# A change to a kernel

A Trainium2 kernel in raw Bass. Each change is traced through the code before it is run; then its result is given, and at the end why.

## The inputs

From the reference program:

~~~python
D_MODEL = 1024
BATCH = 1
SEQ = 1024
DEPTH = 2
N_MIXERS = 2
EPS = 1e-6
A_HEADS = 8
A_HEAD_DIM = D_MODEL // A_HEADS
A_KEY_DIM = A_HEADS * A_HEAD_DIM
A_VAL_DIM = A_HEADS * A_HEAD_DIM
A_QKV_DIM = 2 * A_KEY_DIM + A_VAL_DIM
A_IN_DIM = A_QKV_DIM + A_VAL_DIM + 2 * A_HEADS
CONV_WIDTH = 4
CHUNK = 64
B_HEADS = 8
B_HEAD_DIM = D_MODEL // B_HEADS
B_WIDTH = B_HEADS * B_HEAD_DIM
B_IN_DIM = 4 * B_WIDTH
Q_BLOCK = 128
N_A_LAYERS = (DEPTH + 1) // 2
N_B_LAYERS = DEPTH // 2
kernel_name = 'hybrid_gated_deltanet_stick_breaking'
_drawn_inputs = setup_inputs
def setup_inputs(seed: int = 0) -> dict:
    key = jax.random.key(seed)
    ks = jax.random.split(key, 14)
    f32 = jnp.float32
    x = jax.random.normal(ks[0], (BATCH, SEQ, D_MODEL), f32)
    norm_w = 1.0 + 0.02 * jax.random.normal(ks[1], (DEPTH, D_MODEL), f32)
    a_w_in = jax.random.normal(ks[2], (N_A_LAYERS, D_MODEL, A_IN_DIM), f32) * D_MODEL ** -0.5
    a_conv_w = jax.random.normal(ks[3], (N_A_LAYERS, CONV_WIDTH, A_QKV_DIM), f32) * CONV_WIDTH ** -0.5
    a_a_log = jnp.log(jax.random.uniform(ks[4], (N_A_LAYERS, A_HEADS), f32, 1.0, 16.0))
    dt = jnp.exp(jax.random.uniform(ks[5], (N_A_LAYERS, A_HEADS), f32, np.log(1e-3), np.log(1e-1)))
    a_dt_bias = dt + jnp.log(-jnp.expm1(-dt))
    a_o_norm = 1.0 + 0.02 * jax.random.normal(ks[6], (N_A_LAYERS, A_HEAD_DIM), f32)
    a_w_out = jax.random.normal(ks[7], (N_A_LAYERS, A_VAL_DIM, D_MODEL), f32) * A_VAL_DIM ** -0.5
    b_w_in = jax.random.normal(ks[8], (N_B_LAYERS, D_MODEL, B_IN_DIM), f32) * D_MODEL ** -0.5
    b_w_out = jax.random.normal(ks[9], (N_B_LAYERS, B_WIDTH, D_MODEL), f32) * B_WIDTH ** -0.5
    final_norm_w = 1.0 + 0.02 * jax.random.normal(ks[10], (D_MODEL,), f32)
    return {'x': x, 'norm_w': norm_w, 'a_w_in': a_w_in, 'a_conv_w': a_conv_w, 'a_a_log': a_a_log,
            'a_dt_bias': a_dt_bias, 'a_o_norm': a_o_norm, 'a_w_out': a_w_out,
            'b_w_in': b_w_in, 'b_w_out': b_w_out, 'final_norm_w': final_norm_w}
def setup_inputs(seed=0):
    import zlib
    import numpy as np
    out = dict(_drawn_inputs(seed))
    spreads = {}
    factors = {}
    for name, (base, spread) in spreads.items():
        noise = np.random.default_rng([zlib.crc32(name.encode()), seed]).standard_normal(out[name].shape)
        drawn = base * np.exp(spread * noise) if base else spread * noise
        out[name] = __import__('jax').numpy.asarray(drawn.astype(out[name].dtype))
    for name, factor in factors.items():
        out[name] = (out[name] * factor).astype(out[name].dtype)
    return out
~~~

## The kernel

This version passes the check below. Parts that the changes do not touch are left out, as marked.

~~~python
from contextlib import ExitStack
from math import log
import concourse.bass as bass
from concourse import mybir
ALU = mybir.AluOpType
ACT = mybir.ActivationFunctionType
F32 = mybir.dt.float32
F32R = mybir.dt.float32r
P = 128
D = 1024
T = 1024
KB = D // P
NC = T // P
H = 8
# ... lines 15 to 46 left out
    def __init__(self, handle, per, credit=0):
        self.handle, self.per, self.credit = handle, per, credit
    def wait(self, eng, rnd, n):
        eng.wait_ge(self.handle, (rnd + self.credit) * self.per + n)
def build(nc, x, norm_w, a_w_in, a_conv_w, a_a_log, a_dt_bias, a_o_norm, a_w_out,
          b_w_in, b_w_out, final_norm_w, out):
    V, A, G, PE = nc.vector, nc.scalar, nc.gpsimd, nc.tensor
# ... lines 54 to 62 left out
    with ExitStack() as ctx:
        def sb(name, shape, dt=F32, stack=ctx):
            return stack.enter_context(nc.sbuf_tensor(name, shape, dt))
        def sem(name):
            return ctx.enter_context(nc.semaphore(name))
        psum = ctx.enter_context(nc.psum_tensor("psum", [P, 8, HALF], F32))
# ... lines 69 to 83 left out
        ident = sb("ident", [P, P])
# ... lines 85 to 90 left out
        NORM_COL, ONORM_COL = 96, 120
# ... lines 92 to 109 left out
        def sd(name, shape):
            return sb(name, shape, stack=delta_mem)
        conv = late
        kT = sd("kT", [P, 2, NC, P])
        qT = sd("qT", [P, 2, NC, P])
        decT = sd("decT", [P, 2, NC, P])
        invT = sd("invT", [P, 2, NC, P])
        k_tail = sd("k_tail", [P, NC, P])
        v_beta = sd("v_beta", [P, NC, P])
        low_mem = ExitStack()
        dec = sb("dec", [P, NC, P], stack=low_mem)
# ... lines 121 to 123 left out
        sumT = sb("sumT", [P, 2, NC, P], F32R, sums_mem)
        sums_mem.close()
        Lb = sd("Lb", [P, 2, 4, P])
        inv = sd("inv", [P, 2, 4, P])
# ... lines 128 to 130 left out
        inv_first = sd("inv_first", [P, 2, 4, SIDE])
        raw = sd("raw", [P, 2, 3 + T])
        z_s = sd("z_s", [P, T])
        o_nrm = sd("o_nrm", [P, HALF])
        o_sq = sd("o_sq", [P, HALF])
        o_gated = sd("o_gated", [P, HALF])
        sq_hi = sb("sq_hi", [P, 2, T], F32R, delta_mem)
# ... lines 138 to 143 stand in the diff
        v_new = sd("v_new", [P, P])
        state = sd("state", [P, 2, P])
        ones_r = sb("ones_r", [P, P], F32R, delta_mem)
        upto = sd("upto", [P, P])
        after = sb("after", [P, P], F32R, delta_mem)
        level = sd("level", [P, LEVELS, P])
        own_block = sd("own_block", [P, BLOCKS])
        own_col = sd("own_col", [P, SMALL])
        small_L = sd("small_L", [P, NC, SMALL])
        small_T = sd("small_T", [P, NC, SMALL])
        terms = sd("terms", [P, NC, SMALL])
# ... lines 155 to 157 left out
        def flat(t):
            return t.rearrange("p a b -> p (a b)")
        def flat4(t):
            return t[:, :, :, :].rearrange("p a b c -> p (a b c)")
        gtmp = flat(k_tail[:, 0:2, :]).rearrange("p (i n h) -> p i n h", i=4, n=NC)
        eg = flat4(inv)
        row_L = flat4(Xs)[:, 0:2 * NC * SMALL].rearrange("p (a n c) -> p a n c", a=2, n=NC)
        sq_kq = (flat(dec[:, :, :]), flat4(Xs))
# ... lines 166 to 192 left out
        def sig(name, per, credit=0):
            return Signal(sem(name), per, credit)
# ... lines 195 to 216 left out
        gate_pe, gate_dve, gate_act = sem("gate_pe"), sem("gate_dve"), sem("gate_act")
# ... lines 218 to 228 left out
        sq_ready = sig("sq_ready", 2)
        sq_hi_done, sq_lo_done = sig("sq_hi_done", 2), sig("sq_lo_done", 2)
        sum_in = sig("sum_in", 2)
        sums_ready = sig("sums_ready", 2)
# ... lines 233 to 239 stand in the diff
        gram_done = sig("gram_done", 4)
        qg_done = sig("qg_done", 1)
        tok_ready = sig("tok_ready", 4)
        tok_done = sig("tok_done", 4)
        lb_done = [sig(f"lb_done{g}", LEVELS) for g in range(2)]
# ... lines 245 to 296 left out
        TAIL = [("out", cb) for cb in range(KB)] + [("again", cb) for cb in range(2, KB)]
        SEQ += TAIL
        NUMBER = {key: n for n, key in enumerate(SEQ)}
# ... lines 300 to 345 left out
        def split_hi(key):
# ... lines 347 to 354 left out
            A.activation(hi_tiles(key), raw_tiles(key), ACT.Copy).then_inc(hi_done, 1)
        def split_lo(key):
            G.wait_ge(hi_done, NUMBER[key] + 1)
            G.tensor_tensor(lo_tiles(key), raw_tiles(key), hi_tiles(key).bitcast(F32),
                            ALU.subtract).then_inc(lo_done, 1)
# ... lines 360 to 432 left out
        def factor_hi(f):
# ... lines 434 to 442 left out
            A.activation(ring(w_hi, f), left(f), ACT.Copy).then_inc(s_hi, 1)
        def factor_sums(p):
# ... lines 445 to 450 left out
            G.tensor_tensor(w_sum[:, 1], w_sum[:, 0], raw[:, 0, low], ALU.subtract).then_inc(s_made, 1)
            G.tensor_tensor(raw[:, 1, low], raw[:, 0, low], raw[:, 1, low], ALU.subtract).then_inc(s_made, 1)
        def factor_lo(f):
            G.wait_ge(s_hi, f + 1)
            G.tensor_tensor(ring(w_lo, f), left(f), ring(w_hi, f).bitcast(F32), ALU.subtract).then_inc(s_lo, 1)
            if f >= 4 and ORDER[(f - 4) % 7] == "p2":
                G.wait_ge(s_lo, f + 1)
                G.tensor_tensor(left(f), left(f), w_sum[:, 1], ALU.subtract).then_inc(s_made, 1)
# ... lines 459 to 517 left out
        def tail_group(key):
            PE.wait_ge(lo_done, NUMBER["out", key[1]] + 1)
            PE.wait_ge(proj_taken, FIRST["out", 0] + (1, 3)[key[1] - 2] if key in TAIL[2:4] else FIRST[key] - 1)
            tail_products(key, FIRST[key], half_range(int(key[0] == "again")), range(KB)).then_inc(proj_ready, 1)
        SECOND_BANKS = (3, 5)
# ... lines 523 to 525 left out
        def second_block(half, first, last):
            if first == 0 and last > 0:
                PE.wait_ge(lo_done, NUMBER["out", 1] + 1)
            for k in range(first, last):
                for part in range(3):
                    mm = PE.matmul(psum[:, SECOND_BANKS[half]], (w_hi, w_hi, w_lo)[part][:, buffer(("out", 1)), k],
                                   (u_hi, u_lo, u_hi)[part][:, k, half_range(half)],
# ... lines 533 to 561 left out
        def ended(t, s):
            blocks, first, last = fill_range(t, s)
            ends = []
            for key in blocks:
                size = 6 * heads_of(key)
                for half, end in enumerate((size - 3 if key in BY_K else size // 2, size)):
                    if first < end <= last:
                        ends.append((key, half))
                first, last = first - size, last - size
# ... lines 571 to 576 stand in the diff
            return view.rearrange("p n (b t s) -> p n b t s", t=2, s=SMALL << (l - 1))[:, :, :, side]
        def packed(view, l):
            return view.rearrange("p n (b s) -> p n b s", s=SMALL << (l - 1))
        def changed_rows(l):
            return P - (SMALL << (l - 1))
        def half_range(half):
            return slice(half * HALF, (half + 1) * HALF)
# ... lines 584 to 591 left out
        Q_BLOCKS = list(range(NC - 1, -1, -1))
# ... lines 593 to 595 left out
        def half_of(tensor, half):
            return tensor[:, 4 * half:4 * half + 4, :]
        def bank(n, blocks=4):
            return psum[:, n, 0:blocks * P].rearrange("p (a b) -> p a b", a=blocks)
        def banks(n):
            return psum[:, n:n + 2, :].rearrange("p a b -> p (a b)")
        ACT_HOME = (2, 5)
        def turned(cb):
            return banks(2 + 2 * (cb % 3))
# ... lines 605 to 607 left out
        gate_bank = banks(2).rearrange("p (n c) -> p n c", n=NC)
# ... lines 609 to 611 left out
        def _(sp):
# ... lines 613 to 639 left out
            def store_o(t, half):
                sp.wait_ge(oa_lo, 2 * t + half + 1)
                sp.dma_start(o_rows[t, :, :, half_range(half)], o_part_a[:, :, :].bitcast(F32)).then_inc(o_out[half], 16)
# ... lines 643 to 659 left out
            for k in range(EARLY):
                sp.wait_ge(u_free, k + 1)
                for i, part in enumerate((u_hi, u_lo)):
# ... lines 663 to 666 left out
            norm_done.wait(sp, H - 1, 2)
# ... lines 668 to 673 left out
            def load_pair(p):
# ... lines 675 to 681 left out
                for i, col in enumerate(((0, D), (3 * D, 2 * D))[p % 2]):
                    sp.dma_start(raw_of(p)[:, i], wb_v[:, :, col + h * P:col + (h + 1) * P]).then_inc(pair_in[p % 2], 16)
            def store_b(h, part_no):
                half = 1 - part_no
                sp.wait_ge(bo_lo, 2 * h + part_no + 1)
                sp.dma_start(b_rows[h][:, :, half_range(half)], o_part[:, :, half_range(half)].bitcast(F32)).then_inc(b_out[half], 16)
            def load_b(k):
                for half in range(2):
                    sp.wait_ge(b_out[half], 16 * (k + 1))
                for i, part in enumerate((u_lo, u_hi)):
# ... lines 692 to 736 left out
        def _(pool):
# ... lines 738 to 741 left out
            G.memset(ident[:, :], 0.0).then_inc(consts, 1)
            select(ident[:, :], 0, 1, [[-1, P]], ALU.not_equal, 1.0, 1)
# ... lines 744 to 788 left out
            G.tensor_copy(after[:, :], after_f).then_inc(masks_done, 1)
            G.tensor_copy(ones_r[:, :], ones[:, :]).then_inc(masks_done, 1)
            def decay_sums(h, n):
# ... lines 792 to 794 left out
                G.tensor_tensor(sumT[:, n], upto[:, :].unsqueeze(1).broadcast_to((P, NC, P)),
                                g_parts[:, n].bitcast(F32)[:, h, :].unsqueeze(2).broadcast_to((P, NC, P)),
                                ALU.mult).then_inc(sum_in.handle, 1)
            def level_mask(h, l, g):
# ... lines 799 to 804 left out
                if l == 0:
                    G.tensor_tensor(Lb[:, g], half_of(dec, g), level[:, l:l + 1].broadcast_to((P, 4, P)), ALU.mult
                                    ).then_inc(lb_done[g].handle, 1)
                else:
                    mask = columns(level[:, l:l + 1], l, 0)
                    G.tensor_tensor(packed(Lb[:, g, :, 0:SIDE], l), columns(half_of(dec, g), l, 0),
                                    mask.broadcast_to((P, 4, *mask.shape[2:])), ALU.mult
# ... lines 812 to 818 stand in the diff
                for l, at in enumerate((5, 6, LEVEL_AT[1] + 1, LEVEL_AT[2] + 1)):
                    if s == at:
                        for g in range(2):
                            level_mask(h, l, g)
                if s >= SLOTS - 2 and h + 1 < H:
# ... lines 824 to 841 left out
            def add_b_squares():
                for cb in range(1, KB):
# ... lines 844 to 846 left out
                    r = half_range(0)
                    G.tensor_tensor(acc[:, r], acc[:, r], sq[:, cb % 2, r], ALU.add).then_inc(b_acc, 1)
            def input_lo(name, first=0, last=HALF_KB):
                for j in range(first, last):
                    pool.wait_ge(ub_hi, HI_ORDER.index((name, j)) + 1)
                    src = b12[:, j] if name == "p4" else right(o_raw, t_raw, name, j)
                    G.tensor_tensor(right(u_lo, t_lo, name, j), src, right(u_hi, t_hi, name, j).bitcast(F32),
                                    ALU.subtract).then_inc(ub_lo_pool, 1)
# ... lines 855 to 893 left out
        def _(act):
# ... lines 895 to 899 left out
            def input_hi(name, j):
                dst, src, scale = right(u_hi, t_hi, name, j), right(o_raw, t_raw, name, j), 1.0
                if name in ("p1", "p2", "p3"):
# ... lines 903 to 905 left out
                    src = xT(cb)[:, half_range(1 if name == "p3" else 0)]
                    scale = cols[:, NORM_COL + KB + cb:NORM_COL + KB + cb + 1]
# ... lines 908 to 915 left out
                A.activation(dst, src, ACT.Copy, scale=scale).then_inc(ub_hi, 1)
            def scaled_b12(j):
                A.activation(b12[:, j], xT(j)[:, half_range(1)], ACT.Copy,
                             scale=cols[:, NORM_COL + KB + j:NORM_COL + KB + j + 1]).then_inc(b12_done, 1)
            def b_square(cb):
                r = half_range(0)
# ... lines 922 to 924 left out
            def b_square_late(cb):
# ... lines 926 to 929 left out
                A.activation(late_square(cb), xT(cb)[:, half_range(1)], ACT.Square).then_inc(b_sq, 1)
            def u_upper(cb):
                act.wait_ge(xt_ready, cb + 1)
                A.activation(u_hi[:, cb, :], turned(cb), ACT.Copy, scale=cols[:, NORM_COL + cb:NORM_COL + cb + 1]
                             ).then_inc(u_hi_done, 1)
            def inverse_rms(rnd):
                act.wait_ge(nsum_ready, rnd + 1)
                A.activation(rsb[:, :], banks(2), ACT.Ln, bias=eps_d[:, 0:1], scale=1.0 / D).then_inc(nln_done, 1)
                act.wait_ge(nln_done, rnd + 1)
                A.activation(rsb[:, :], rsb[:, :], ACT.Exp, scale=-0.5).then_inc(nrs_done, 1)
            def output_upper(h, part_no):
                t = half_range(1 - part_no)
                bo_done.wait(act, h, part_no + 1)
                A.activation(o_part[:, 1, t], o_row[:, 0, t], ACT.Copy).then_inc(bo_hi, 1)
            def take(key, half, dst):
                act.wait_ge(proj_ready, FIRST[key] + half + 1)
                A.activation(dst, psum[:, half], ACT.Copy).then_inc(proj_taken, 1)
            A.preload_act_table_set(LN_EXP)
            act.wait_ge(cols_done, 1)
            for cb in range(KB):
                u_upper(cb)
                square(0, cb)
                if cb in ACT_HOME:
                    A.activation(xT(cb), turned(cb), ACT.Copy).then_inc(xt_act, 1)
# ... lines 954 to 958 left out
            for half in range(2):
                take("gate", half, gate_T[:, half_range(half)])
# ... lines 961 to 965 left out
            A.activation(gtmp[:, 0], logits[:, :, 0:H], ACT.Exp, scale=-1.0).then_inc(gate_act, 1)
            act.wait_ge(row_in, 32)
            A.activation(row_a[:, 2], row_a[:, 0], ACT.Exp).then_inc(gate_act, 1)
            act.wait_ge(gate_dve, 3)
            A.activation(gtmp[:, 2], gtmp[:, 1], ACT.Abs).then_inc(gate_act, 1)
            act.wait_ge(gate_act, 3)
            A.activation(gtmp[:, 2], gtmp[:, 2], ACT.Exp, scale=-1.0).then_inc(gate_act, 1)
            act.wait_ge(gate_act, 4)
            A.activation(gtmp[:, 2], gtmp[:, 2], ACT.Ln, bias=1.0).then_inc(gate_act, 1)
            act.wait_ge(gate_dve, GATE_RAW)
            A.activation(g_parts[:, 0], graw[:, :, :], ACT.Copy).then_inc(graw_hi, 1)
            act.wait_ge(gate_pe, 4)
            gsum = [psum[:, 4, 64 * i:64 * i + 64].rearrange("p (h n) -> p h n", h=H) for i in range(3)]
            A.activation(gtmp[:, 0].rearrange("p n h -> p (n h)").rearrange("p (h n) -> p h n", h=H),
# ... lines 980 to 985 stand in the diff
                        if n == 0:
                            lb_done[g].wait(act, h - 1, LEVELS)
                        else:
                            inv_mm[g].wait(act, h - 1, INV_MM)
# ... lines 990 to 992 left out
                A.activation(sq_hi[:, n], sq_kq[n], ACT.Copy).then_inc(sq_hi_done.handle, 1)
# ... lines 994 to 1008 left out
            def norm_scale(t, half):
                osum_ready.wait(act, t, half + 1)
                A.activation(o_rs[:, :], psum[:, 5 if half == 0 else 2], ACT.Ln, bias=eps_d[:, 0:1], scale=1.0 / P
                             ).then_inc(oln_done.handle, 1)
                oln_done.wait(act, t, half + 1)
                A.activation(o_rs[:, :], o_rs[:, :], ACT.Exp, scale=-0.5).then_inc(ors_ready.handle, 1)
# ... lines 1015 to 1021 left out
            def late_hi(t, half):
                og_done.wait(act, t, half + 1)
                A.activation(u_hi[:, t, half_range(half)], o_raw[:, t, half_range(half)], ACT.Copy
                             ).then_inc(ol_hi, 1)
            def stored_hi(t, half):
# ... lines 1027 to 1031 left out
                A.activation(o_part_a[:, 0], o_gated[:, :], ACT.Copy).then_inc(oa_hi, 1)
            def recur(t, s):
                n = s // 3
                if s % 3 == 1:
                    vn_ready.wait(act, t, n + 1)
                    A.activation(v_new[:, :], psum[:, 2, P:2 * P], ACT.Copy).then_inc(vn_done.handle, 1)
# ... lines 1038 to 1043 left out
            def prepare(h, s):
                c = h % 2
                if s == 0:
                    for n in range(2):
                        sums_ready.wait(act, h, n + 1)
                        A.activation(rs_kq[n], banks(4 + 2 * n), ACT.Ln, bias=eps_d[:, 0:1]
                                     ).then_inc(ln_done.handle, 1)
                if s == 1:
                    for n in range(2):
                        ln_done.wait(act, h, n + 1)
# ... lines 1054 to 1066 stand in the diff
                    if s == LEVEL_AT[l] - 1:
                        if l < LEVELS - 1:
                            for g in range(2):
                                if l == 1:
                                    t0_done[g].wait(act, h, 1)
                                else:
                                    inv_up[g].wait(act, h, l - 1)
                                A.activation(packed(inv_first[:, g], l), columns(half_of(invT[:, h % 2], g), l, 0),
                                             ACT.Copy).then_inc(inv_ev[g].handle, 1)
                        for g in range(2):
                            inv_mm[g].wait(act, h, 3 * l - 2)
                            if l < LEVELS - 1:
                                A.activation(inv[0:SIDE, g], psum[0:SIDE, 4 + 2 * g].rearrange("p (i c) -> p i c", i=4),
                                             ACT.Copy).then_inc(inv_ev[g].handle, 1)
                            else:
                                A.activation(inv[0:SIDE, g, :, 0:SIDE], corners(4 + 2 * g), ACT.Copy
                                             ).then_inc(inv_ev[g].handle, 1)
                    if s == LEVEL_AT[l]:
                        for g in range(2):
                            inv_mm[g].wait(act, h, 3 * l - 1)
                            A.activation(Xs[0:SIDE, g, :, 0:SIDE], corners(4 + 2 * g), ACT.Copy
# ... lines 1088 to 1142 left out
            def take_plain(g):
                act.wait_ge(pair_ready, g + 1)
                A.activation(b_raw[:, g % 2, half_range(g // 2)], psum[:, g % 2], ACT.Copy).then_inc(pair_act, 1)
            def take_pair(p, name):
                first = 0 if p % 2 == 0 else 2
                n, dst = (1, b_raw[:, first + 1]) if name == "p1" else (2, b_raw[:, first])
# ... lines 1149 to 1156 left out
                A.activation(dst[:, half_range(0)], pair_bank(p, name), ACT.Copy).then_inc(pair_act, 1)
# ... lines 1158 to 1187 left out
            def weights(h, s):
                w, slot = (Q_BLOCKS[s] + 1) * P, s % 2
                arg_done.wait(act, h, s + 1)
                A.activation(stick[:, slot, 0:w], stick[:, slot, 0:w], ACT.Exp).then_inc(a_done.handle, 1)
            def softplus(h, s, last_weights=False):
                w, slot, bk = (Q_BLOCKS[s] + 1) * P, s % 2, 2 + 2 * (s % 2)
                mask_done.wait(act, h, s + 1)
                A.activation(soft[:, slot, 0:w], banks(bk)[:, 0:w], ACT.Abs).then_inc(soft_a.handle, 1)
# ... lines 1196 to 1198 left out
                A.activation(soft[:, slot, 0:w], soft[:, slot, 0:w], ACT.Exp, scale=-1.0).then_inc(soft_b.handle, 1)
                soft_b.wait(act, h, s + 1)
                A.activation(soft[:, slot, 0:w], soft[:, slot, 0:w], ACT.Ln, bias=1.0).then_inc(soft_c.handle, 1)
            def last_upper(part_no):
                t = half_range(1 - part_no)
                bo_done.wait(act, H - 1, part_no + 1)
                A.activation(u_hi[:, H - 1, t], o_raw[:, H - 1, t], ACT.Copy).then_inc(u_hi_done, 1)
# ... lines 1206 to 1249 left out
            def inverse_rms_of_tokens(n):
# ... lines 1251 to 1259 left out
                A.activation(fin_s[:, n, 1:2], fin_s[:, n, 1:2], ACT.Exp, scale=-0.5).then_inc(fin_rs, 1)
# ... lines 1261 to 1265 left out
        def _(dve):
# ... lines 1267 to 1271 left out
            def input_lo(name, j):
                dst, hi = right(u_lo, t_lo, name, j), right(u_hi, t_hi, name, j).bitcast(F32)
                dve.wait_ge(ub_hi, HI_ORDER.index((name, j)) + 1)
                if name in ("p6", "b12"):
                    V.tensor_tensor(dst, b12[:, j] if name == "b12" else right(o_raw, t_raw, name, j), hi, ALU.subtract).then_inc(ub_lo_dve, 1)
# ... lines 1277 to 1288 left out
            def sums_t(j):
# ... lines 1290 to 1294 left out
                V.scalar_tensor_tensor(out=t3, in0=xT(HALF_KB + j)[:, half_range(1)],
                                       scalar=cols[:, high_col:high_col + 1], in1=b12[:, j],
                                       op0=ALU.mult, op1=ALU.subtract).then_inc(t_made, 1)
# ... lines 1298 to 1301 left out
                V.scalar_tensor_tensor(out=t4, in0=xT(HALF_KB + j)[:, half_range(0)],
                                       scalar=cols[:, high_col:high_col + 1], in1=t2,
                                       op0=ALU.mult, op1=ALU.subtract).then_inc(t_made, 1)
            def take_pair(p, name):
# ... lines 1306 to 1308 left out
                dst, so_far = {"p6": (one[:, after_half], two[:, before]), "p7": (two[:, after_half], two[:, before]),
# ... lines 1310 to 1321 left out
                V.tensor_tensor(dst, so_far, pair_bank(p, name), ALU.add).then_inc(pair_dve, 1)
# ... lines 1323 to 1358 left out
            dve.wait_ge(gate_act, 1)
# ... lines 1360 to 1366 left out
            dve.wait_ge(gate_act, 5)
# ... lines 1368 to 1375 left out
            V.tensor_tensor(g_parts[:, 1], graw[:, :, :], g_parts[:, 0].bitcast(F32), ALU.subtract
                            ).then_inc(gate_dve, 1)
            def conv_tap(h, tap_no):
# ... lines 1379 to 1381 left out
                if w == 0:
                    if h > 0:
                        if s == 2:
                            tok_ready.wait(dve, h - 1, 4)
                        else:
                            norm_done.wait(dve, h - 1, 2)
# ... lines 1388 to 1394 left out
            def take_a(key, half):
# ... lines 1396 to 1411 left out
                V.tensor_tensor(raw[:, slot, 3 + half * HALF:3 + (half + 1) * HALF], psum[:, half],
                                rsb[:, half_range(half)], ALU.mult).then_inc(proj_taken, 1)
# ... lines 1414 to 1416 left out
            dve.wait_ge(gate_act, 6)
# ... lines 1418 to 1421 left out
            def add_output(cb, group, first_late):
# ... lines 1423 to 1426 left out
                V.tensor_tensor(xT(cb)[:, half_range(half)], psum[:, group % 2], xT(cb)[:, half_range(half)], ALU.add
# ... lines 1428 to 1433 left out
            def late_lo(t, half, n):
                dve.wait_ge(ol_hi, n)
                V.tensor_tensor(u_lo[:, t, half_range(half)], o_raw[:, t, half_range(half)],
                                u_hi[:, t, half_range(half)].bitcast(F32), ALU.subtract
# ... lines 1438 to 1442 left out
            def norm_o(t, half):
# ... lines 1444 to 1448 left out
                dst = o_gated[:, :]
# ... lines 1450 to 1452 left out
                else:
                    dve.wait_ge(proj_ready, FIRST["z", H - 1] + 2)
                    dst = o_raw[:, t, half_range(half)]
                V.tensor_tensor(dst, o_nrm[:, :], z_s[:, half_range(half)], ALU.mult).then_inc(og_done.handle, 1)
            def stored_lo(t, half):
                dve.wait_ge(oa_hi, 2 * t + half + 1)
                V.tensor_tensor(o_part_a[:, 1], o_gated[:, :], o_part_a[:, 0].bitcast(F32), ALU.subtract
                                ).then_inc(oa_lo, 1)
            def recur(t, s):
# ... lines 1462 to 1475 left out
                                               scalar=gates[:, t, 3, n:n + 1], in1=psum[:, 2, 2 * P:3 * P],
                                               op0=ALU.mult, op1=ALU.add).then_inc(state_done.handle, 1)
                if s == 12:
                    copy_o(t, 0)
                if s == 15:
                    norm_o(t, 0)
            def gram(h, half):
                c = h % 2
                dec_ready.wait(dve, h, 3)
                gram_ready.wait(dve, h, 2 * half + 1)
                for i in range(4):
                    n = 4 * half + i
                    L = V.scalar_tensor_tensor(out=dec[:, n, :], in0=psum[:, (6, 4)[half], i * P:(i + 1) * P],
                                               scalar=gates[:, h, 0, n:n + 1], in1=dec[:, n, :],
                                               op0=ALU.mult, op1=ALU.mult)
                L.then_inc(gram_done.handle, 1)
                gram_ready.wait(dve, h, 2 * half + 2)
                dec_mask.wait(dve, h, 1)
                dT = half_of(decT[:, c], half)
                V.tensor_tensor(dT, bank((7, 5)[half]), dT, ALU.mult).then_inc(gram_done.handle, 1)
            def tokens(h, half):
                tok_ready.wait(dve, h, 2 * half + 1)
                for n, (dst, g) in enumerate(((k_tail, 2), (v_beta, 0))):
                    tok_ready.wait(dve, h, 2 * half + n + 1)
                    V.tensor_tensor(half_of(dst, half), bank(((5, 7), (4, 6))[half][n]),
                                    gates[:, h, g, 4 * half:4 * half + 4].unsqueeze(2).broadcast_to((P, 4, P)),
                                    ALU.mult).then_inc(tok_done.handle, 1)
            def small_blocks(h):
# ... lines 1504 to 1510 left out
                V.tensor_tensor(small_L[:, :, :], own, small_L[:, :, :], ALU.subtract).then_inc(small_in.handle, 1)
# ... lines 1512 to 1526 left out
            def prepare(h, s):
                c = h % 2
                if s == 2:
                    for n, (dst, part_no) in enumerate(((kT, 1), (qT, 0))):
# ... lines 1531 to 1536 stand in the diff
                    dec_ready.wait(dve, h, 2)
                    V.tensor_tensor(flat(qT[:, c]), flat(qT[:, c]), eg, ALU.mult).then_inc(qg_done.handle, 1)
                if s == 6:
                    small_blocks(h)
                    broadcast_row(h, 1)
                if ROWS_AT <= s < ROWS_AT + 5:
                    for r in range(3 * (s - ROWS_AT) + 1, 3 * (s - ROWS_AT) + 4):
                        solve_row(h, r)
                if s == 12:
                    small_done.wait(dve, h, SMALL - 1)
                    for g in range(2):
                        V.tensor_tensor(half_of(invT[:, c], g).rearrange("p n (b r) -> p n b r", b=BLOCKS),
# ... lines 1549 to 1552 left out
                for l in range(1, LEVELS):
                    if s == LEVEL_AT[l] + 1:
                        for g in range(2):
                            inv_mm[g].wait(dve, h, 3 * l)
                            rows = changed_rows(l)
                            joined = columns(half_of(invT[:, c], g)[0:rows], l, 1)
                            change = psum[0:rows, 5 + 2 * g, 0:4 * SIDE].rearrange("p (i c) -> p i c", i=4)
                            V.tensor_tensor(joined, joined, packed(change, l), ALU.subtract
                                            ).then_inc(inv_up[g].handle, 1)
                if s == 22:
                    tokens(h, 1)
            V.tensor_reduce(own_col[:, :], ident[:, :].rearrange("p (b c) -> p c b", b=BLOCKS),
                            axis=mybir.AxisListType.X, op=ALU.add).then_inc(small_const, 1)
# ... lines 1566 to 1572 stand in the diff
                V.tensor_tensor(sq_lo[n][:, :], sq_kq[n], sq_hi[:, n].bitcast(F32), ALU.subtract
                                ).then_inc(sq_lo_done.handle, 1)
            for part_no, part in enumerate("qkv"):
                if part != "q":
# ... lines 1577 to 1584 left out
            for t in range(-1, H):
                for s in range(SLOTS):
# ... lines 1587 to 1598 left out
                    for n, at in enumerate(LATE_AT):
# ... lines 1600 to 1638 left out
            def scale_v(h, half):
                vt_ready.wait(dve, h, half + 1)
                V.tensor_tensor(half_of(b_v, half), bank(7),
                                rs_tok[:, 4 * half:4 * half + 4].unsqueeze(2).broadcast_to((P, 4, P)),
                                ALU.mult).then_inc(vt_done.handle, 1)
            def mask(h, s):
                qb = Q_BLOCKS[s]
                diag = banks(2 + 2 * (s % 2))[:, qb * P:(qb + 1) * P]
                sc_ready.wait(dve, h, s + 1)
                V.tensor_tensor(diag, diag, causal[:, :], ALU.min).then_inc(mask_done.handle, 1)
            def softplus_sum(h, s):
                w, slot, bk = (Q_BLOCKS[s] + 1) * P, s % 2, 2 + 2 * (s % 2)
                soft_c.wait(dve, h, s + 1)
                V.scalar_tensor_tensor(out=soft[:, slot, 0:w], in0=banks(bk)[:, 0:w], scalar=0.0,
# ... lines 1653 to 1660 left out
            def exponent(h, s):
                w, slot, bk = (Q_BLOCKS[s] + 1) * P, s % 2, 2 + 2 * (s % 2)
                scan_done.wait(dve, h, s + 1)
                V.tensor_tensor(stick[:, slot, 0:w], banks(bk)[:, 0:w], stick[:, slot, 0:w],
                                ALU.subtract).then_inc(arg_done.handle, 1)
            def copy_aT(h, s, g):
# ... lines 1667 to 1670 left out
                V.tensor_copy(aT[:, s % 2, 4 * g:4 * g + n], bank(6, n)).then_inc(at_done.handle, 1)
            def gate_out(h, part_no):
                half = 1 - part_no
                t = slice(half * HALF, (half + 1) * HALF)
                dst = o_row[:, 0, t] if h < H - 1 else o_raw[:, h, t]
# ... lines 1676 to 1679 left out
                V.tensor_tensor(dst, psum[:, 7], b_g[:, t], ALU.mult).then_inc(bo_done.handle, 1)
            def last_lower(part_no):
                t = half_range(1 - part_no)
                dve.wait_ge(u_hi_done, KB + part_no + 1)
                V.tensor_tensor(u_lo[:, H - 1, t], o_raw[:, H - 1, t], u_hi[:, H - 1, t].bitcast(F32),
                                ALU.subtract).then_inc(u_lo_done, 1)
            def attend(h, follow):
                fill = Fill(None if not follow else lambda e: ended_pair(14 * h + 11 + e), GROUP)
                if not follow:
# ... lines 1689 to 1691 left out
                    mask(h, 2)
                ended_pair(14 * h + 10)
                if not follow:
                    for s in range(NC):
                        if 1 <= s < NC - 2:
                            mask(h, s + 2)
# ... lines 1698 to 1772 left out
            def add_block(key, half):
# ... lines 1774 to 1778 left out
                bk = SECOND_BANKS[half] if key == TAIL[1] else half if key == TAIL[0] else tail_bank(g)
                V.tensor_tensor(xT(cb)[:, half_range(half)], psum[:, bk],
                                xT(cb)[:, half_range(half)], ALU.add).then_inc(proj_taken, 1)
# ... lines 1782 to 1805 left out
        def _(pe):
            def block_sum(rnd):
                acc_done.wait(pe, rnd, KB - 2)
                pe.wait_ge(consts_d, 2)
                for n, part in enumerate((acc[:, :], sq[:, (KB - 1) % 2])):
                    if n == 1:
                        sq_done.wait(pe, rnd, KB)
                    for half in range(2):
                        mm = PE.matmul(psum[:, 2 + half], ones[:, :], part[:, half_range(half)], start=n == 0, stop=n == 1)
                mm.then_inc(nsum_ready, 1)
            def rms_to_tokens(rnd):
                pe.wait_ge(nrs_done, rnd + 1)
                for n in range(NC):
                    mm = PE.matmul(psum[:, 5, n:n + 1], rsb[:, n * P:(n + 1) * P], ident[:, 0:1],
# ... lines 1820 to 1830 left out
            PE.transpose(psum[:, 0, 0:P], rows[:, :], ident[:, :]).then_inc(cols_ready, 1)
            pe.wait_ge(cols_done, 1)
            for cb in range(KB):
# ... lines 1834 to 1836 left out
                for n in range(NC):
                    mm = PE.transpose(psum[:, 2 + 2 * (cb % 3) + n // 4, n % 4 * P:(n % 4 + 1) * P],
                                      x_stage[:, n, cb * P:(cb + 1) * P], ident[:, :])
# ... lines 1840 to 1849 left out
            for n in range(NC):
                mm = PE.transpose(gate_bank[:, n, :], gate_T[:, n * P:(n + 1) * P], ident[:, :])
# ... lines 1852 to 1856 left out
            flat_g = flat(graw[:, :, :])
            pe.wait_ge(gate_dve, GATE_RAW + 1)
            pe.wait_ge(masks_done, 2)
            for i, m in enumerate((upto, after, ones)):
                dst = psum[:, 4, 64 * i:64 * i + 64]
                if m is after:
                    for n in range(2):
                        mm = PE.matmul(dst, m[:, :], g_parts[:, n].rearrange("p h n -> p (h n)"), start=n == 0, stop=n == 1)
                else:
                    mm = PE.matmul(dst, m[:, :], flat_g, start=True, stop=True)
# ... lines 1867 to 1873 left out
            def recur(t, s):
# ... lines 1875 to 1896 left out
                if s % 3 == 2:
# ... lines 1898 to 1904 left out
                    mm = PE.matmul(psum[:, 3, quarter], v_new[:, :], decT[:, c, n, :], start=n == 0, stop=True)
                    if n % 4 == 3:
                        mm.then_inc(o_ready.handle, 1)
            def turn(h, s):
                l, c = LEVEL_AT.index(s + 1), h % 2
                for g in range(2):
# ... lines 1911 to 1914 left out
                    for i in range(4):
                        if l < LEVELS - 1:
                            mm = PE.transpose(psum[0:SIDE, 4 + 2 * g, i * P:(i + 1) * P], inv_first[:, g, i], ident[:, :])
                        else:
                            mm = PE.transpose(corners(4 + 2 * g)[:, i], invT[0:SIDE, c, 4 * g + i, 0:SIDE],
                                              ident[0:SIDE, 0:SIDE])
                    mm.then_inc(inv_mm[g].handle, 1)
            def prepare(h, s, t):
                c = h % 2
                if s == 0:
# ... lines 1925 to 1928 left out
                    for n in range(2):
# ... lines 1930 to 1932 left out
                        for half in range(2):
                            for i, part in enumerate((sq_hi[:, n], sq_lo[n][:, :])):
                                mm = PE.matmul(psum[:, 4 + 2 * n + half], ones_r[:, :], part[:, half_range(half)],
                                               start=i == 0, stop=i == 1)
                        mm.then_inc(sums_ready.handle, 1)
# ... lines 1938 to 1959 stand in the diff
                                mm = PE.matmul(psum[:, bk, i * P:(i + 1) * P], kT[:, c, n, :], src[:, c, n, :],
                                               start=True, stop=True)
                            mm.then_inc(gram_ready.handle, 1)
                if s in (12, 22):
                    half = 0 if s == 12 else 1
                    gram_done.wait(pe, h, 4)
                    silu_v.wait(pe, h, 1)
                    for n, src in enumerate((flat(kT[:, c]), conv[:, 2])):
                        for i in range(4):
                            blk = 4 * half + i
                            mm = PE.transpose(psum[:, ((5, 7), (4, 6))[half][n], i * P:(i + 1) * P],
                                              src[:, blk * P:(blk + 1) * P], ident[:, :])
# ... lines 1972 to 2020 left out
            def late_squares(first, last):
# ... lines 2022 to 2024 left out
                if last == KB:
                    PE.matmul(psum[:, 2], ones[:, :], acc[:, half_range(0)], start=True, stop=True).then_inc(nsum_ready, 1)
# ... lines 2027 to 2037 left out
            def scores(h, s):
                w, bk, qb = (Q_BLOCKS[s] + 1) * P, 2 + 2 * (s % 2), Q_BLOCKS[s]
                for c in range(0, w, HALF):
                    n = min(HALF, w - c)
                    mm = PE.matmul(psum[:, bk + c // HALF, 0:n], b_q[:, qb * P:(qb + 1) * P],
                                   b_k[:, c:c + n], start=True, stop=True)
                mm.then_inc(sc_ready.handle, 1)
            def transpose_a(h, s, g):
# ... lines 2046 to 2052 left out
                for blk in range(4 * g, 4 * g + n):
                    mm = PE.transpose(psum[:, 6, blk % 4 * P:(blk % 4 + 1) * P],
                                      stick[:, s % 2, blk * P:(blk + 1) * P], ident[:, :])
# ... lines 2056 to 2068 left out
            def transpose_v(h, half):
# ... lines 2070 to 2075 left out
                for i in range(4):
                    n = 4 * half + i
                    mm = PE.transpose(psum[:, 7, i * P:(i + 1) * P],
                                      b_raw[:, 3, n * P:(n + 1) * P], ident[:, :])
# ... lines 2080 to 2167 left out
~~~

## The check

Each version is built for the chip and then run in the instruction-level simulator with its race detector on. The run must end, and the outputs must be finite and agree with the reference within bounds. A version can fail by a data race, a semaphore race, a deadlock, NaN or inf, wrong values, a read of memory that it has not written, or a refusal by the build. The simulator fills memory that was never written with NaN and refuses most reads of bytes that still belong to an earlier tile. The race detector takes semaphore waits and drains, with what follows from them, as order. Queue order serves between TensorE's matmuls and transposes, except in the row-tile case below; on another engine it does not order a compute instruction's write after an earlier compute instruction's read, whatever the distance. It also counts as data races, when nothing orders them, two engines on one PSUM bank and 32-partition quadrant, reads included; two matmuls from different row tiles of one tiling mode into one bank and quadrant; and two Pool instructions in which different Q7 cores both read or both write the same 16 partitions, the cores being counted from each operand's start partition. A wait on an engine's compute instruction covers its earlier compute instructions. Most reads of SBUF or PSUM bytes last written under another tensor's name are refused, padding included.

## Change 1, to the kernel above

~~~diff
--- before.py
+++ after.py
@@ -138,6 +138,7 @@
         o_part_a = sb("o_part_a", [P, 2, HALF], F32R, delta_mem)
         graw = sd("graw", [P, H, NC])
         gates = sd("gates", [P, H, 4, NC])
+        g_col = sd("g_col", [P, H, NC])
         row_a = sd("row_a", [P, 3, H])
         g_parts = sb("g_parts", [P, 2, H, NC], F32R, delta_mem)
         rhs = sd("rhs", [P, P])
@@ -233,7 +234,8 @@
         ln_done = sig("ln_done", 2)
         rs_ready = sig("rs_ready", 2)
         norm_done = sig("norm_done", 2)
-        args_ready = sig("args_ready", 3)
+        args_ready = sig("args_ready", 1)
+        gap_act, gap_dve = sig("gap_act", 1), sig("gap_dve", 1)
         dec_ready = sig("dec_ready", 3)
         dec_mask = sig("dec_mask", 1)
         gram_ready = sig("gram_ready", 4)
@@ -571,6 +573,8 @@
             return ends
         def blocks_ended(t, s):
             return [key for key, half in ended(t, s) if half == 1]
+        def decay_sum(n):
+            return psum[:, 4 + n // 4, n % 4 * P:(n % 4 + 1) * P]
         def corners(n):
             return psum[0:SIDE, n, 0:4 * SIDE].rearrange("p (i c) -> p i c", i=4)
         def columns(view, l, side):
@@ -812,7 +816,7 @@
                                     ).then_inc(lb_done[g].handle, 1)
             def prepare(h, s):
                 if s == 3:
-                    args_ready.wait(pool, h, 3)
+                    dec_ready.wait(pool, h, 2)
                     dT = decT[:, h % 2]
                     G.tensor_tensor(dT, dT, upto[:, :].unsqueeze(1).broadcast_to((P, NC, P)), ALU.mult
                                     ).then_inc(dec_mask.handle, 1)
@@ -980,6 +984,7 @@
                          gsum[0], ACT.Exp).then_inc(gate_act, 1)
             A.activation(gates[:, :, 2, :], gsum[1], ACT.Exp).then_inc(gate_act, 1)
             A.activation(gates[:, :, 3, :], gsum[2], ACT.Exp).then_inc(gate_act, 1)
+            A.activation(g_col[:, :, :], gsum[0], ACT.Copy).then_inc(gate_act, 1)
             def square_kq(h, n):
                 if h > 0:
                     for g in range(2):
@@ -1054,13 +1059,18 @@
                         A.activation(rs_kq[n], rs_kq[n], ACT.Exp, scale=-0.5,
                                      bias=(0.0, q_scale[:, 0:1])[n]).then_inc(rs_ready.handle, 1)
                 if s == 2:
-                    for n, (dst, bk) in enumerate(((flat(decT[:, c]), 6), (eg, 4))):
-                        args_ready.wait(act, h, n + 1)
-                        A.activation(dst, banks(bk), ACT.Exp).then_inc(dec_ready.handle, 1)
+                    args_ready.wait(act, h, 1)
+                    if h == 0:
+                        act.wait_ge(gate_act, 9)
+                    A.activation(eg, banks(4), ACT.Exp).then_inc(dec_ready.handle, 1)
+                    for n in range(NC):
+                        gap = A.activation(decT[:, c, n, :], decay_sum(n), ACT.Relu, bias=g_col[:, h, n:n + 1], scale=-1.0)
+                    gap.then_inc(gap_act.handle, 1)
+                    gap_act.wait(act, h, 1)
+                    A.activation(flat(decT[:, c]), flat(decT[:, c]), ACT.Exp, scale=-1.0).then_inc(dec_ready.handle, 1)
                 if s == 3:
-                    norm_done.wait(act, h, 1)
-                    args_ready.wait(act, h, 3)
-                    A.activation(flat(dec), banks(4), ACT.Copy).then_inc(dec_ready.handle, 1)
+                    gap_dve.wait(act, h, 1)
+                    A.activation(flat(dec), flat(dec), ACT.Exp, scale=-1.0).then_inc(dec_ready.handle, 1)
                 if s == LEVEL_AT[1] - 1:
                     qg_done.wait(act, h, 1)
                 for l in range(1, LEVELS):
@@ -1531,6 +1541,10 @@
                         rs_ready.wait(dve, h, n + 1)
                         V.tensor_tensor(flat(dst[:, c]), conv[:, part_no], rs_kq[n], ALU.mult
                                         ).then_inc(norm_done.handle, 1)
+                    args_ready.wait(dve, h, 1)
+                    for n in range(NC):
+                        gap = V.tensor_scalar(dec[:, n, :], decay_sum(n), g_col[:, h, n:n + 1], 0.0, ALU.subtract, ALU.max)
+                    gap.then_inc(gap_dve.handle, 1)
                 if s in (4, 5):
                     gram(h, s - 4)
                 if s == 5:
@@ -1566,7 +1580,7 @@
             dve.wait_ge(small_const, 1)
             dve.wait_ge(consts, CONSTS_A)
             dve.wait_ge(gate_dve, 7)
-            dve.wait_ge(gate_act, 8)
+            dve.wait_ge(gate_act, 9)
             dve.wait_ge(nrs_done, 1)
             def square_lo(h, n):
                 sq_hi_done.wait(dve, h, turn_of(h, n) + 1)
@@ -1938,22 +1952,16 @@
                 if s == 2:
                     sum_in.wait(pe, h, 2)
                     ln_done.wait(pe, h, 2)
-                    for mask, bk in ((after[:, :], 6), (ones_r[:, :], 4)):
-                        for half in range(2):
-                            for i in range(2):
-                                mm = PE.matmul(bank(bk + half), mask, half_of(sumT[:, i], half),
-                                               start=i == 0, stop=i == 1)
-                        mm.then_inc(args_ready.handle, 1)
-                if s == 3:
-                    dec_ready.wait(pe, h, 2)
-                    for n in range(NC):
-                        mm = PE.transpose(psum[:, 4 + n // 4, n % 4 * P:(n % 4 + 1) * P], decT[:, c, n, :], ident[:, :])
+                    for half in range(2):
+                        for i in range(2):
+                            mm = PE.matmul(bank(4 + half), ones_r[:, :], half_of(sumT[:, i], half), start=i == 0, stop=i == 1)
                     mm.then_inc(args_ready.handle, 1)
                 if s == 4:
                     norm_done.wait(pe, h, 2)
                     for half in range(2):
                         if half == 1:
-                            dec_ready.wait(pe, h, 3)
+                            gap_act.wait(pe, h, 1)
+                            gap_dve.wait(pe, h, 1)
                         for src, bk in ((kT, (6, 4)[half]), (qT, (7, 5)[half])):
                             for i in range(4):
                                 n = 4 * half + i
~~~

### Trace

1. The diff, hunk by hunk.
 - SBUF: adds `g_col`, [P, H, NC] fp32, 256 bytes per partition.
 - Semaphores: `args_ready` goes from 3 to 1 per head; `gap_act` and `gap_dve` are new, 1 per head each.
 - Adds `decay_sum(n)`: bank 4 + n//4, columns n%4*128 onward, so banks 4 and 5 for n = 0..7.
 - Pool, s == 3: the mask of `decT` waits `dec_ready` 2 instead of `args_ready` 3.
 - ACT gates: a ninth `gate_act` increment, copying `gsum[0]` (bank 4) to `g_col`.
 - ACT, s == 2 and 3: exp of banks 4-5 into `eg`, eight Relu reads into `decT`, an exp in place on `decT`, then an exp in place on `dec`; `norm_done` 1 is no longer waited for.
 - DVE, s == 2: eight `tensor_scalar` from banks 4-5 into `dec`.
 - DVE prologue: waits `gate_act` 9 instead of 8.
 - PE: the `after` products in banks 6-7 and the s == 3 transposes go; s == 4 waits on the two gap signals.

2. Are the values the same? `sumT[:, n]` holds `upto[k, j]` times g, and the `ones_r` product gives every partition the running sum G_j. `gsum[0]` is `upto` against `flat_g`, giving G_p in column (h, n), the layout of `g_col`. ACT forms relu(G_p - G_j) and then exp(-that), which for j >= p is exp(G_j - G_p), the former `decT`; for j < p it is 1, and the Pool mask clears it. DVE forms max(G_j - G_p, 0), and exp(-that) gives exp(G_p - G_j) for j <= p and 1 elsewhere, as the unmasked transpose did. Exponents are never positive, so no overflow. The difference of two sums loses some low bits, but both come from fp32-grade sums. The values hold.

3. Who writes `g_col` before its first read? The printed increments are: `gtmp` exp 1, `row_a` 2, abs 3, exp 4, Ln 5, gates 6, 7, 8, and the copy 9. DVE waits 9 ahead of its loop, and ACT waits 9 at h == 0. Later heads follow on both. The copy's read of bank 4 precedes `square_kq` on ACT, and `square_lo` follows DVE's wait for 9. The PE lines that wait before the first square sums are left out, but those products consume `sq_hi` and `sq_lo`, whose signals lie after the copy. This closes.

4. Do the counts balance? `args_ready`: PE increments once per head and both consumers wait (h, 1), that is h + 1. `dec_ready`: `eg` gives 3h+1, `decT` 3h+2, `dec` 3h+3. Pool waits 3h+2 and so masks a finished `decT`; DVE at s == 5 waits 3h+2, which covers `eg`; `gram` waits 3h+3. `gap_act` and `gap_dve` reach 1 at h = 0, 4 at h = 3 and 8 at h = 7, and each wait is h + 1. PE at s == 2 needs only `sum_in` and `ln_done`; ACT and DVE then proceed, and PE at s == 4 waits on both. No cycle is visible.

5. Is a PSUM bank shared? After the last matmul PE raises `args_ready` to h + 1. ACT, in s == 2, has
 `args_ready.wait(act, h, 1)`, then `A.activation(eg, banks(4), ACT.Exp)`, then Relu with source `decay_sum(n)`.
 DVE, in s == 2, has
 `args_ready.wait(dve, h, 1)`, then `V.tensor_scalar(dec[:, n, :], decay_sum(n), ...)`.
 At h = 0 both are released by the value 1. ACT reads bank 4 and bank 5 whole for `eg`, then bank 4 for n = 0..3 and bank 5 for n = 4..7. DVE reads bank 4 for n = 0..3 and bank 5 for n = 4..7. All are 128-partition reads, so all four quadrants are common.

6. Does any wait put one stream behind the other? ACT waits for `gap_act`, its own signal, between its Relu and exp; it waits for `gap_dve` only at s == 3, after all its bank reads. DVE does not wait for `gap_act` or `dec_ready` before its eight reads. Its earlier `rs_ready` waits cover only ACT's s == 1 work, ahead of the `eg` read. At h == 0 ACT's extra wait on `gate_act` 9 is already met. Nothing orders the two, in any head. The Trainium skill's PSUM page says that any two of TensorE, ScalarE and VectorE on the same bank and quadrant collide, ScalarE reads against VectorE reads included, with wrong data in the readers. The check counts it as a race. This fault is met at h = 0.

7. Was the old form free of this? There ACT alone read banks 4-7 at s == 2 and banks 4-5 at s == 3; DVE had no read there. So the exposure comes from the moved read.

8. Is `dec` safe to overwrite by DVE? The removed `norm_done.wait(act, h, 1)` guarded the `dec` write behind the kT product, which reads `rs_kq[0]`. The definition of `rs_kq` is left out; if it lies in `dec`, the DVE write follows a DVE read with no wait on `norm_done`, which queue order does not cover. That would be a second fault of the same kind, unconfirmed by printed lines.

9. Remaining places. `decT[:, c]` was last read by PE two heads earlier, and `args_ready` comes from a later PE instruction, so ACT's write is covered. PE at s == 4 overwrites banks 4-5 only after `gap_act` and `gap_dve`, and `eg`'s read precedes `gap_act` on ACT. Banks 6-7 in half 0 follow `norm_done` 2, itself after the Ln reads. The operands are legal: ACT and DVE may read PSUM, a [P, 1] fp32 bias and scalar are allowed, and outputs are in SBUF. Growth of 256 bytes is small.

10. Weighing: values, counts and PE hand-offs hold. The unordered ACT and DVE reads of banks 4 and 5 occur in every head from the first, with both engines released by the same increment. The possible `dec` hazard points the same way. The forecast is a data race on a PSUM bank.

Verdict before the run: it fails with a data race (chance of passing: 4 in 100).

### Result

The version failed with a data race.

~~~text
PsumBankConflict: PSUM bank conflict (core 0): DVE READ(psum) and the earlier Activation READ(psum) both use PSUM bank 4, partitions 0-31, and nothing orders them: the earlier instruction is Activation instruction #53 and engine DVE is only synchronized with Activation instructions through #48.
Prior Instruction I-1242 : ACT Activation out=[dt.float32@decT_set+384:[[2048, 128], [1, 128]]] in=[dt.float32@psum_set+2432:[[4096, 128], [1, 128]], dt.float32@g_col_set+3:[[64, 128], [1, 1]], -1, 0] func=ActivationFunctionType.Relu 
Current Instruction I-3596 : DVE TensorScalarPtr wait:S[args_ready]>=1 out=[dt.float32@dec_set:[[1024, 128], [1, 128]]] in=[dt.float32@psum_set+2048:[[4096, 128], [1, 128]], dt.float32@g_col_set:[[64, 128], [1, 1]], 0] op0=AluOpType.subtract reverse0=False op1=AluOpType.max reverse1=False apply_transpose=False is_tensor_scalar_addr=False is_scalar_tensor_tensor=False is_tensor_tensor_scan=False negate_second_output=False 
~~~

## Trying a fix

Steps 5 and 6 found it: ACT's Relu I-1242, Activation #53, and DVE's I-3596 read bank 4, with DVE synchronized only through #48. DVE must follow `gap_act`. Step 8's likely `dec` overwrite, resting on left-out `rs_kq`, needs `norm_done` 2 as well.

~~~diff
--- before.py
+++ after.py
@@ -1542,5 +1542,6 @@
                         V.tensor_tensor(flat(dst[:, c]), conv[:, part_no], rs_kq[n], ALU.mult
                                         ).then_inc(norm_done.handle, 1)
-                    args_ready.wait(dve, h, 1)
+                    norm_done.wait(dve, h, 2)
+                    gap_act.wait(dve, h, 1)
                     for n in range(NC):
                         gap = V.tensor_scalar(dec[:, n, :], decay_sum(n), g_col[:, h, n:n + 1], 0.0, ALU.subtract, ALU.max)
~~~

`gap_act` comes from the eighth Relu, after every ACT read of banks 4 and 5, and that chain already follows `args_ready`. `norm_done` 2 puts the `dec` writes behind both products. ACT at s == 2 prints no wait on `gap_dve`, so no printed cycle arises. The main risk is a left-out ACT wait on later DVE work, or an old `args_ready` count in a left-out line. Passing is likely. Chance of passing: 83 in 100.

The patched version passed the check.

The run confirms that DVE's reads behind `gap_act`, with `norm_done` 2, satisfy the check; the patched version was not run on a chip. This cures the conflict and keeps the change. It gives up any overlap of ACT's and DVE's reads at s == 2, even in different banks. The `norm_done` line guesses at `rs_kq` and, untested alone, is not proven. DVE need not be the one to follow: ACT could instead wait on `gap_dve` before its reads, which was not tried. The wait that change 1 removed asked for `norm_done` 1, so the hazard of step 8 does not by itself need 2.

## Why change 1 failed

The rule is the check's: two engines on one bank and 32-partition quadrant need an order between them, reads included. A shared release by one PE signal gives none. Before the change, in the printed lines, only ACT read these banks at s == 2 and 3.

A chip would be harmed when the streams overlap, which no printed wait prevents: the Trainium skill's PSUM page measured ScalarE reads against VectorE reads raising PSUM_COLLISION, colliding readers mostly getting wrong data. No chip run of this kernel is shown.

The trace in hindsight. Step 6 decided it: "Nothing orders the two, in any head"; the run stopped at head 0.

Step 3 has one false item: "gates 6, 7, 8". The sixth increment comes from the exp into `gtmp[:, 0]`; only 7 and 8 write `gates`. The total of 9 stands.

Step 8 rested on the left-out `rs_kq`, and said so. The patched version waits for `norm_done` 2 before the `dec` writes, so it does not have that possible second race; in the failing version it is likely but not shown by a run. Steps 2 and 9 are not settled by the failing run, which stopped first; the patched version keeps the same arithmetic and `g_col`, and its pass supports step 2.

To carry over. When a PSUM access is moved to another engine, check that waits or drains order it against every other engine's access to the same bank and quadrant, because ScalarE and VectorE reads collide too.
